# A change to a kernel

A Trainium2 kernel in raw Bass. Each change is traced through the code before it is run; then its result is given, and at the end why.

## The inputs

From the reference program:

~~~python
D_MODEL = 1024
BATCH = 1
SEQ = 256
DEPTH = 2
DEC_BATCH = 8
DEC_SEQ = 4
PAST_LEN = 1024
PAGE_SIZE = 128
N_HEADS_A = 8
HEAD_DIM_A = 64
MOBA_BLOCK = 256
MOBA_TOPK = 3
Q_CHUNK = 16
N_HEADS_R = 4
KEY_DIM_R = 128
VAL_DIM_R = 128
RET_CHUNK = 128
D_FF = 2816
EPS = 1e-6
NEG_INF = -1e30
W_A = N_HEADS_A * HEAD_DIM_A
W_RK = N_HEADS_R * KEY_DIM_R
W_RV = N_HEADS_R * VAL_DIM_R
SPLITS = (W_A, W_A, W_A, W_RK, W_RK, W_RV, W_RV, D_MODEL, D_MODEL)
D_IN = W_A * 3 + W_RK * 2 + W_RV * 2 + D_MODEL * 2
kernel_name = 'moba_retention_macaron_decode_step'
_drawn_inputs = setup_inputs
def setup_inputs(seed: int = 0) -> dict:
    key = jax.random.key(seed)
    ks = jax.random.split(key, 32)
    f32 = jnp.float32
    n_pages = PAST_LEN // PAGE_SIZE
    n_used = DEC_BATCH * n_pages
    n_pool = n_used + max(1, n_used // 4)
    def nrm(k, shape, scale):
        return jax.random.normal(k, shape, f32) * scale
    def gain(k, shape):
        return 1.0 + 0.05 * jax.random.normal(k, shape, f32)
    perm = jax.random.permutation(ks[5], n_pool).astype(jnp.int32)
    return {
        'x_prompt': nrm(ks[0], (BATCH, SEQ, D_MODEL), 1.0),
        'x_sample': nrm(ks[1], (DEC_BATCH, DEC_SEQ, D_MODEL), 1.0),
        'cache_k': nrm(ks[2], (DEPTH, n_pool, PAGE_SIZE, N_HEADS_A, HEAD_DIM_A), 1.0),
        'cache_v': nrm(ks[3], (DEPTH, n_pool, PAGE_SIZE, N_HEADS_A, HEAD_DIM_A), 1.0),
        'state_ret': nrm(ks[4], (DEPTH, DEC_BATCH, N_HEADS_R, KEY_DIM_R, VAL_DIM_R), 1.0),
        'page_table': perm[:n_used].reshape(DEC_BATCH, n_pages),
        'g_ffn1': gain(ks[6], (DEPTH, D_MODEL)),
        'w1_ffn1': nrm(ks[7], (DEPTH, D_MODEL, D_FF), D_MODEL ** -0.5),
        'w3_ffn1': nrm(ks[8], (DEPTH, D_MODEL, D_FF), D_MODEL ** -0.5),
        'w2_ffn1': nrm(ks[9], (DEPTH, D_FF, D_MODEL), D_FF ** -0.5),
        'g_mix': gain(ks[10], (DEPTH, D_MODEL)),
        'w_in': nrm(ks[11], (DEPTH, D_MODEL, D_IN), D_MODEL ** -0.5),
        'g_q': gain(ks[12], (DEPTH, HEAD_DIM_A)),
        'g_k': gain(ks[13], (DEPTH, HEAD_DIM_A)),
        'gn_gain': gain(ks[14], (DEPTH, W_RV)),
        'gn_bias': nrm(ks[15], (DEPTH, W_RV), 0.02),
        'w_pa': nrm(ks[16], (DEPTH, W_A, D_MODEL), W_A ** -0.5),
        'w_pr': nrm(ks[17], (DEPTH, W_RV, D_MODEL), W_RV ** -0.5),
        'w_o': nrm(ks[18], (DEPTH, D_MODEL, D_MODEL), D_MODEL ** -0.5),
        'g_ffn2': gain(ks[19], (DEPTH, D_MODEL)),
        'w1_ffn2': nrm(ks[20], (DEPTH, D_MODEL, D_FF), D_MODEL ** -0.5),
        'w3_ffn2': nrm(ks[21], (DEPTH, D_MODEL, D_FF), D_MODEL ** -0.5),
        'w2_ffn2': nrm(ks[22], (DEPTH, D_FF, D_MODEL), D_FF ** -0.5),
    }
def setup_inputs(seed=0):
    import zlib
    import numpy as np
    out = dict(_drawn_inputs(seed))
    spreads = {}
    factors = {'gn_bias': 6.427, 'g_q': 2.889}
    for name, (base, spread) in spreads.items():
        noise = np.random.default_rng([zlib.crc32(name.encode()), seed]).standard_normal(out[name].shape)
        drawn = base * np.exp(spread * noise) if base else spread * noise
        out[name] = __import__('jax').numpy.asarray(drawn.astype(out[name].dtype))
    for name, factor in factors.items():
        out[name] = (out[name] * factor).astype(out[name].dtype)
    return out
~~~

## The kernel

This version passes the check below. Parts that the changes do not touch are left out, as marked.

~~~python
from contextlib import ExitStack
import math
import numpy as np
import concourse.bass as bass
from concourse import mybir
F32 = mybir.dt.float32
F32R = mybir.dt.float32r
I32 = mybir.dt.int32
ALU = mybir.AluOpType
ACT = mybir.ActivationFunctionType
AX = mybir.AxisListType.X
ds = bass.ds
P = 128
D_MODEL, D_FF, DEPTH = 1024, 2816, 2
SEQ, DEC_BATCH, DEC_SEQ = 256, 8, 4
TS = DEC_BATCH * DEC_SEQ
T = SEQ + TS
PAST, PAGE, N_POOL = 1024, 128, 80
N_PAGES = PAST // PAGE
H_A, D_A = 8, 64
H_R, D_R = 4, 128
# ... lines 22 to 26 left out
CW = 2 * P
# ... lines 28 to 43 left out
    v = layer * SLABS + n
    return v % 4, v // 4
ZQ, ZK, ZV, ZQR, ZKR, ZVR, TOK, ZGR, ZGA, ZN = 0, 4, 8, 12, 16, 20, 24, 40, 44, 52
# ... lines 47 to 53 stand in the diff
    C_AT[_name] = (_at, _n)
    _at += _n
C_N = _at
GL = 3 * KC + 2 * H_R + 2
G_FFN1, G_MIX, G_FFN2, G_GN, G_GB, G_Q, G_K = 0, 8, 16, 24, 28, 32, 33
G_PARTS = ((G_FFN1, KC), (G_MIX, KC), (G_FFN2, KC), (G_GN, H_R), (G_GB, H_R), (G_Q, 1), (G_K, 1))
# ... lines 60 to 63 left out
def constants():
    c = {n: np.zeros((P, w), np.float64) for n, w in C_SHAPES}
    r = np.arange(P)
    c["ident"][:] = np.eye(P)
# ... lines 68 to 70 left out
    c["causal"][:, 0:P] = np.where(d <= 0, d, -1e32)
    d = np.arange(SEQ)[None, :] - (r[:, None] + P)
    c["causal"][:, P:] = np.where(d <= 0, d, -1e32)
    q, h, jb = r % 4, (r // 4) % H_A, r // 32
    s8 = np.array([8.0 * slope(x) for x in h])
    c["pastb"][:] = s8[:, None] * (r[None, :] - q[:, None])
    c["pageb"][:] = s8[:, None] * (P * np.arange(N_PAGES)[None, :] - PAST)
    for g in range(2):
        for t in range(TS):
            ok = (t // 4 == 4 * g + jb) & (t % 4 <= q)
            c["newb"][:, g * TS + t] = np.where(ok, s8 * (t % 4 - q), NEG)
    ks = D_R ** -0.5
    for hh in range(H_R):
        lg = log_decay(hh)
        d = np.arange(SEQ)[None, :] - r[:, None]
        m = np.where(d >= 0, np.exp(lg * np.maximum(d, 0)), 0.0) * ks
        c["decay"][:, hh * SEQ:(hh + 1) * SEQ] = m
        for t in range(2):
            c["kdecay"][:, t * H_R + hh] = np.exp(lg * (SEQ - 1.0 - (t * P + r))) * ks
        c["kdecay"][:, 2 * H_R + hh] = np.exp(lg * (DEC_SEQ - 1.0 - r % 4)) * ks
        i = np.arange(TS)
# ... lines 92 to 98 stand in the diff
    return slabs if slabs <= 2 else 2 * (slabs - 1)
class Signal:
    def __init__(self, sem, per_layer, credit=0, step=1):
        self.sem, self.per_layer, self.credit, self.step = sem, per_layer, credit, step
    def after(self, layer, n):
        return (layer * self.per_layer + (n + self.credit)) * self.step
def trunk(nc, x_prompt, x_sample, cache_k, cache_v, state_ret, page_table, g_ffn1, w1_ffn1, w3_ffn1, w2_ffn1,
# ... lines 106 to 108 left out
    with ctx:
        def sb(name, shape, dt=F32):
            return ctx.enter_context(nc.sbuf_tensor(name, shape, dt))
        def signal(name, per_layer=1, credit=0, step=1):
            return Signal(ctx.enter_context(nc.semaphore(name)), per_layer, credit, step)
# ... lines 114 to 143 left out
        v_tok = over("v_tok", [P, 3, 512], F32, TOK * chunk)
        kd_tok = over("kd_tok", [P, 3, 512], F32, TOK * chunk + 6144)
        vr_tok = over("vr_tok", [P, 3, 512], F32, TOK * chunk + 12288)
        oa_hi = over("oa_hi", [P, 4, T], F32R, ZQ * chunk)
        oa_lo = over("oa_lo", [P, 4, T], F32R, ZK * chunk)
        or_hi = over("or_hi", [P, 4, T], F32R, ZQR * chunk)
        or_lo = over("or_lo", [P, 4, T], F32R, ZKR * chunk)
# ... lines 151 to 153 left out
        k_tok = o_all[:, :, :, :].rearrange("p a c t -> p (a c t)")[:, 0:1536].rearrange("p (t n) -> p t n", t=3)
        oT, orT = o_all[:, 0], o_all[:, 1]
        wk = work[:, :, :].rearrange("p a n -> p (a n)")
        squares = wk[:, 0:KC * T].rearrange("p (c t) -> p c t", c=KC)
        pair_flat = pair_buf[:, :, :, :, :].rearrange("p a b c t -> p (a b c t)")
        qk_squares = pair_flat.rearrange("p (c t) -> p c t", c=8)
        squares_r = pair_flat[:, 0:4 * T].rearrange("p (c t) -> p c t", c=4)
        state_p = pair_flat[:, 4 * T:4 * T + 512].rearrange("p (h e) -> p h e", h=H_R)
# ... lines 162 to 174 stand in the diff
            at, n = C_AT[name]
            return const[:, at + lo:at + (n if hi is None else hi)]
        ident, ones, heads = cst("ident"), cst("ones"), cst("heads")
        ps = ctx.enter_context(nc.psum_tensor("ps", [P, 8, 512], F32))
# ... lines 179 to 202 left out
        tok_act = signal("tok_act", 3)
        tok_dve = signal("tok_dve", 1)
        kv_stored = signal("kv_stored", 4, 0, 16)
        state_loaded = [signal(f"state_loaded{s}", 2, 0, 16) for s in range(2)]
# ... lines 207 to 215 stand in the diff
        ret_dve = signal("ret_dve", H_R)
        gn_mean, gn_cen, gn_sq, gn_var, gn_ln, gn_rstd = (signal(n) for n in ("gn_mean", "gn_cen", "gn_sq", "gn_var", "gn_ln", "gn_rstd"))
        gr_silu, or_done, or_hi_done, or_lo_done = (signal(n) for n in ("gr_silu", "or_done", "or_hi_done", "or_lo_done"))
# ... lines 219 to 255 left out
        def _(sp):
# ... lines 257 to 265 left out
            for layer in range(DEPTH):
# ... lines 267 to 282 left out
                def load_state(h):
                    src = state_ret[ds(layer, 1), :, h, :, :].rearrange("l b d e -> d (l b) e")
                    sp.dma_start(state[:, h % 2], src).then_inc(state_loaded[h % 2].sem, 16)
                def store_state(h):
                    sp.wait_ge(ret_dve.sem, ret_dve.after(layer, h + 1))
                    sp.dma_start(state_sample[ds(layer, 1), :, h, :, :].rearrange("l b d e -> d (l b) e"),
                                 state[:, h % 2]).then_inc(state_stored[h % 2].sem, 16)
# ... lines 290 to 306 left out
                sp.wait_ge(ret_act.sem, ret_act.after(layer, H_R))
# ... lines 308 to 320 left out
        def _(pool):
# ... lines 322 to 324 left out
            for layer in range(DEPTH):
# ... lines 326 to 342 left out
                wait(tok_act, 1)
                pool.dma_start(k_prompt[ds(layer, 1), 0].rearrange("l (t p) h d -> p (l t) (h d)", p=P),
                               k_tok[:, 0:2, :]).then_inc(kv_stored.sem, 16)
                pool.dma_start(k_sample[ds(layer, 1)].rearrange("l b s h d -> (l b s) (h d)"),
                               k_tok[0:TS, 2, :]).then_inc(kv_stored.sem, 16)
                wait(tok_act, 2)
                pool.dma_start(v_prompt[ds(layer, 1), 0].rearrange("l (t p) h d -> p (l t) (h d)", p=P),
                               v_tok[:, 0:2, :]).then_inc(kv_stored.sem, 16)
                pool.dma_start(v_sample[ds(layer, 1)].rearrange("l b s h d -> (l b s) (h d)"),
                               v_tok[0:TS, 2, :]).then_inc(kv_stored.sem, 16)
# ... lines 353 to 359 left out
            pool.dma_start(y_sample.rearrange("b s d -> (b s) d"), stage[0:TS, 2, :]).then_inc(y_stored.sem, 16)
            pool.wait_ge(y_stored.sem, 32)
        @block.scalar
        def _(act):
# ... lines 364 to 373 left out
            for layer in range(DEPTH):
                def hi(q, k, chunks=KC):
# ... lines 376 to 378 left out
                    act.activation(w_hi[:, k % 2, 0:chunks * CW], raw[:, at, 0:chunks * CW], ACT.Copy).then_inc(hi_done.sem, 1)
# ... lines 380 to 396 left out
                def up_hi(f, i, buf):
                    act.wait_ge(up_prod.sem, up_prod.after(layer, f * UP_PAIRS + 1) + i)
                    act.activation(hid_hi[:, ds(i * 2, 2), :], hid_f[:, buf], ACT.Copy).then_inc(hid_hi_done.sem, 1)
# ... lines 400 to 452 left out
                def k_transposed(u, half):
                    if half == 0:
# ... lines 455 to 464 stand in the diff
                        cols = slice(256 * n, min(256 * n + 256, PAST + TS))
                        last = act.activation(S[:, g, cols], S[:, g, cols], ACT.Exp, bias=small[:, g, 8 + n:9 + n],
                                              scale=SCALE_A, accum_out=small[:, g, 16 + n:17 + n])
                    last.then_inc(sm_exp.sem, 1)
                def sample_transposed(g):
                    act.wait_ge(sm_tr.sem, sm_tr.after(layer, g + 1))
                    act.activation(probT[:, g].rearrange("p n r -> p (n r)").rearrange("p (a m) -> p a m", a=2),
                                   ps[:, 2:4, :], ACT.Copy).then_inc(sm_tr_act.sem, 1)
                def heads_out(g):
                    act.wait_ge(pv_tr.sem, pv_tr.after(layer, g + 1))
                    for half in range(2):
                        rows = slice(64 * half, 64 * half + 64)
                        src = ps[rows, 6, :].rearrange("p (c j h q) -> p c j h q", c=4, j=4, q=4)[:, :, :, half, :]
# ... lines 478 to 483 stand in the diff
                def ret_state_p(h):
                    act.wait_ge(ret_out.sem, ret_out.after(layer, h + 1))
                    act.activation(state_p[:, h, :], ps[:, 6, 0:P], ACT.Copy).then_inc(ret_act.sem, 1)
                for u in range(2 * N_PAGES):
                    k_transposed(u, 0)
                    if u % 2 == 0:
# ... lines 490 to 502 stand in the diff
                        hi_, tile = i % 4, i // 4
                        cols = slice(0, P) if tile == 0 else slice(P, 3 * P)
                        last = act.activation(prob_p[hb][:, hi_, cols], prob_p[hb][:, hi_, cols], ACT.Exp,
# ... lines 506 to 508 left out
                def prompt_transposed(hb):
# ... lines 510 to 512 left out
                    act.activation(probT_p[:, :, :].rearrange("p h k -> p (h k)")[:, 0:512], ps[:, 4, :], ACT.Copy).then_inc(pp_tr_act.sem, 1)
                def prompt_out(hb):
                    act.wait_ge(pp_out.sem, pp_out.after(layer, hb + 1))
                    act.activation(oT[:, 2 * hb:2 * hb + 2, 0:SEQ], ps[:, 2 + hb, :].rearrange("p (c t) -> p c t", c=2), ACT.Copy)\
# ... lines 517 to 520 left out
                hi_slab(ZIN + 15)
                sample_transposed(1)
                act.wait_ge(z_done.sem, z_done.after(layer, evicted(14)))
# ... lines 524 to 537 stand in the diff
                act.wait_ge(z_done.sem, z_done.after(layer, evicted(18)))
                act.activation(z[:, ZGA:ZGA + KC, :], z[:, ZGA:ZGA + KC, :], ACT.Sigmoid).then_inc(gates_done.sem, 1)
                prompt_exp(0)
# ... lines 541 to 545 left out
                act.activation(squares_r, ps[:, 2:6, 0:T], ACT.Ln, bias=eps_col, scale=1.0 / D_R).then_inc(gn_ln.sem, 1)
# ... lines 547 to 552 left out
                act.activation(or_hi[:, :, :], orT, ACT.Copy).then_inc(or_hi_done.sem, 1)
# ... lines 554 to 559 left out
                act.activation(oa_hi[:, :, :], oT, ACT.Copy).then_inc(oa_hi_done.sem, 1)
# ... lines 561 to 563 left out
                act.activation(z[:, ZV:ZV + 4, :], z[:, ZV:ZV + 4, :], ACT.Sigmoid)
                act.activation(z[:, ZVR:ZVR + 4, :], z[:, ZVR:ZVR + 4, :], ACT.Sigmoid).then_inc(gates_done.sem, 1)
                def merge_hi(i):
                    act.wait_ge(merged.sem, merged.after(layer, i + 1))
                    act.activation(mg_hi[:, 2 * i:2 * i + 2, :], hid_f[:, i % 2], ACT.Copy).then_inc(mg_hi_done.sem, 1)
# ... lines 569 to 591 left out
            for t in range(3):
                rows = P if t < 2 else TS
                act.activation(stage[0:rows, t, 0:512], ps[0:rows, 2 * t, :], ACT.Copy).then_inc(last_act.sem, 1)
        @block.tensor
        def _(pe):
# ... lines 597 to 601 left out
            for c in range(KC):
                for t in range(3):
                    rows = P if t < 2 else TS
# ... lines 605 to 609 left out
            pe.transpose(ps[:, 0, 0:DEPTH * GL], gain_rows[:, :], ident[0:DEPTH * GL, 0:DEPTH * GL]).then_inc(first_tr.sem, 1)
            pe.wait_ge(gains_done.sem, 1)
            for layer in range(DEPTH):
                def half_slab(q, n, t, bank, hi, lo, k0, chunks, start=True, stop=True):
                    if t == 0:
                        pe.wait_ge(split_done.sem, split_done.after(layer, n + 1) + q * 4)
                    for k in range(chunks):
                        cols = slice(k * CW + t * P, k * CW + t * P + P)
# ... lines 618 to 624 left out
                def slab_by_chunks(n, bank, hi, lo, ready, before):
                    pe.wait_ge(split_done.sem, split_done.after(layer, n + 1))
                    for k in range(KC):
                        if k % 2 == 0:
                            pe.wait_ge(ready.sem, ready.after(layer, before + k // 2 + 1))
                        for t in range(2):
                            cols = slice(k * CW + t * P, k * CW + t * P + P)
# ... lines 632 to 665 left out
                def quarter(m, t, part):
# ... lines 667 to 670 left out
                    for k in range(4 * part, 4 * part + 4):
                        cols = slice(k * CW + t * P, k * CW + t * P + P)
                        last = triple(ps[:, t, 0:T], w_hi[:, m % 2, cols], w_lo[:, slot(layer, ZIN + m)[0], cols],
# ... lines 674 to 681 left out
                def qk_sums(n):
                    pe.wait_ge(qk_sq.sem, qk_sq.after(layer, n + 1))
                    if n:
                        pe.wait_ge(qk_ln.sem, qk_ln.after(layer, n))
# ... lines 686 to 696 stand in the diff
                    pe.wait_ge(kt_act.sem, kt_act.after(layer, 2 * u + half))
                    pe.wait_ge(kt_dve.sem, kt_dve.after(layer, 2 * u + half))
                    for j in range(2):
                        for c in range(4):
                            last = pe.transpose(ps[:, 4 + j, c * P:(c + 1) * P], kv[:, u % 2, 2 * half + j, c * P:(c + 1) * P], ident)
# ... lines 702 to 723 left out
                for u in range(2 * N_PAGES):
# ... lines 725 to 730 left out
                    if u == 2:
                        pe.wait_ge(qk_done.sem, qk_done.after(layer, 2))
                        for g in range(2):
                            for c in range(4):
                                last = pe.matmul(ps[:, 7, g * TS:(g + 1) * TS], q_blocks[:, c, 4 * g:4 * g + 4, :].rearrange("p b n -> p (b n)"),
                                                 z[:, ZK + c, SEQ:T], start=c == 0, stop=c == 3)
# ... lines 737 to 755 stand in the diff
                        pe.wait_ge(tok_act.sem, tok_act.after(layer, 3))
                        pe.wait_ge(sc_read.sem, sc_read.after(layer, 16))
                    else:
                        pe.wait_ge(sm_tr_act.sem, sm_tr_act.after(layer, 1))
                        pe.wait_ge(sm_tr_dve.sem, sm_tr_dve.after(layer, 1))
                    for n in range(N_PAGES):
                        pe.transpose(ps[:, 2 + n // 4, (n % 4) * P:(n % 4 + 1) * P], S[:, g, n * P:(n + 1) * P], ident)
                    pe.transpose(ps[0:TS, 6, 0:P], S[:, g, PAST:PAST + TS], ident).then_inc(sm_tr.sem, 1)
                def value_unit(v):
                    g, n = v // 8, v % 8
                    if n == 0:
# ... lines 767 to 770 left out
                        pe.matmul(ps[:, 7, :], probT_new[:, g, :], v_tok[0:TS, 2, :], start=True, stop=False, skip_group_check=True)
                    for j in range(4):
                        if j % 2 == 0:
                            pe.wait_ge(kv_loaded[n % 2][j // 2].sem, kv_loaded[n % 2][j // 2].after(layer, 8 + v // 2 + 1))
                        rows = slice(32 * j, 32 * j + 32)
                        last = pe.matmul(ps[rows, 7, :], probT[:, g, n, rows], kv[:, n % 2, j, :],
# ... lines 777 to 779 left out
                def values_transposed(g):
# ... lines 781 to 783 left out
                    for c in range(4):
                        last = pe.transpose(ps[:, 6, c * (P - 8):c * (P - 8) + P], o_sample[:, c * P:(c + 1) * P], ident)
                    last.then_inc(pv_tr.sem, 1)
                def ret_inner(h):
                    if h:
                        pe.wait_ge(ret_in.sem, ret_in.after(layer, h))
                    else:
                        pe.wait_ge(sm_tr_act.sem, sm_tr_act.after(layer, 2))
                    kr, qr = z[:, ZKR + h, :], z[:, ZQR + h, :]
# ... lines 793 to 825 stand in the diff
                def prompt_scores(hb):
                    if hb == 0:
                        pe.wait_ge(ret_dve.sem, ret_dve.after(layer, H_R))
                        pe.wait_ge(ret_act.sem, ret_act.after(layer, H_R))
# ... lines 830 to 832 left out
                    for i in (0, 2, 1, 3):
                        h = 4 * hb + i
                        rows = slice(64 * (h % 2), 64 * (h % 2) + 64)
                        q, k = z[rows, ZQ + h // 2, :], z[rows, ZK + h // 2, :]
# ... lines 837 to 842 left out
                        last = pe.matmul(far, q[:, P:SEQ], k[:, 0:SEQ], start=True, stop=True)
# ... lines 844 to 854 left out
                def prompt_out(hb):
                    pe.wait_ge(pp_tr_act.sem, pp_tr_act.after(layer, hb + 1))
                    pe.wait_ge(pp_tr_dve.sem, pp_tr_dve.after(layer, hb + 1))
                    for i in range(4):
                        h = 4 * hb + i
                        out = ps[64 * (i % 2):64 * (i % 2) + 64, 2 + hb, (i // 2) * SEQ:(i // 2 + 1) * SEQ]
                        cols = slice(h * D_A, (h + 1) * D_A)
                        pe.matmul(out[:, 0:P], v_tok[:, 0, cols], probT_p[:, i, 0:P], start=True, stop=True)
                        pe.matmul(out[:, P:SEQ], v_tok[:, 0, cols], probT_p[:, i, P:SEQ], start=True, stop=False)
                        last = pe.matmul(out[:, P:SEQ], v_tok[:, 1, cols], probT_p[:, i, SEQ:384], start=False, stop=True)
                    last.then_inc(pp_out.sem, 1)
                def group_mean():
                    pe.wait_ge(ret_o_read.sem, ret_o_read.after(layer, H_R))
                    pe.wait_ge(pp_biased.sem, pp_biased.after(layer, 1))
                    for h in range(H_R):
                        last = pe.matmul(ps[:, 2 + h, 0:T], ones, orT[:, h, :], start=True, stop=True)
                    last.then_inc(gn_mean.sem, 1)
                def group_var():
                    pe.wait_ge(gn_sq.sem, gn_sq.after(layer, 1))
                    for h in range(H_R):
# ... lines 875 to 886 left out
                value_unit(2)
                ret_inner(0)
# ... lines 889 to 894 stand in the diff
                ret_states(0)
# ... lines 896 to 901 stand in the diff
                quarter(15, 1, 1)
                ret_states(1)
                quarter(16, 0, 0)
# ... lines 905 to 916 stand in the diff
                value_unit(9)
                quarter(17, 1, 0)
# ... lines 919 to 973 left out
            for t in range(3):
                rows = P if t < 2 else TS
# ... lines 976 to 979 left out
        def _(dve):
# ... lines 981 to 1005 left out
            for layer in range(DEPTH):
# ... lines 1007 to 1018 left out
                def x_add(i, slab_n, bank, factor, last_of=None):
                    dve.wait_ge(slab_used.sem, slab_used.after(layer, slab_n + 1 if last_of is None else 0))
                    dve.scalar_tensor_tensor(xT[:, 2 * i:2 * i + 2, :], ps[:, bank:bank + 2, 0:T], factor,
                                             xT[:, 2 * i:2 * i + 2, :], ALU.mult, ALU.add).then_inc(x_done.sem, 1)
# ... lines 1023 to 1037 left out
                def up_gated(f, i, slabs, buf):
                    dve.wait_ge(rms_rstd.sem, rms_rstd.after(layer, 2 * f + 1))
                    dve.wait_ge(slab_used.sem, slab_used.after(layer, slabs + 1) + i * 2)
                    dve.tensor_tensor(silu[:, buf], ps[:, 4 * buf:4 * buf + 2, 0:T], rstd2, ALU.mult).then_inc(up_gate.sem, 1)
                def up_linear(f, i, slabs, buf):
                    dve.wait_ge(slab_used.sem, slab_used.after(layer, slabs + 2) + i * 2)
                    dve.tensor_tensor(hid_f[:, buf], ps[:, 4 * buf + 2:4 * buf + 4, 0:T], rstd2, ALU.mult).then_inc(up_read.sem, 1)
                def up_product(f, i, buf):
                    dve.wait_ge(silu_done.sem, silu_done.after(layer, f * UP_PAIRS + 1) + i)
                    dve.wait_ge(up_read.sem, up_read.after(layer, f * UP_PAIRS + 1) + i)
                    dve.tensor_tensor(hid_f[:, buf], silu[:, buf], hid_f[:, buf], ALU.mult).then_inc(up_prod.sem, 1)
# ... lines 1049 to 1094 left out
                def z_copy(m):
                    dve.wait_ge(slab_used.sem, slab_used.after(layer, ZIN + m + 1))
                    dve.tensor_tensor(z[:, 2 * m:2 * m + 2, :], ps[:, 2 * m:2 * m + 2, 0:T], rstd2, ALU.mult).then_inc(z_done.sem, 1)
                def z_half(m, t):
# ... lines 1099 to 1102 left out
                    dve.tensor_tensor(z[:, z_place(m) + t, :], ps[:, t, 0:T], rstd[:, :], ALU.mult).then_inc(z_done.sem, 1)
                def qk_norm(n, g):
                    dve.wait_ge(qk_rstd.sem, qk_rstd.after(layer, n + 1))
                    dve.scalar_tensor_tensor(z[:, 4 * n:4 * n + 4, :], z[:, 4 * n:4 * n + 4, :], gain[:, g:g + 1], qk_squares[:, 4 * n:4 * n + 4, :],
                                             ALU.mult, ALU.mult).then_inc(qk_done.sem, 1)
# ... lines 1108 to 1119 left out
                for c in range(4):
                    for half in range(2):
                        rows, col = slice(64 * half, 64 * half + 64), 8 * c + 4 * half
                        last = dve.tensor_copy(q_blocks[rows, c, :, col:col + 4],
                                               z[rows, ZQ + c, SEQ:T].rearrange("p (b q) -> p b q", b=8))
# ... lines 1125 to 1135 left out
                def scores_read(u):
                    g, n = u // 8, u % 8
                    dve.wait_ge(sc_done.sem, sc_done.after(layer, u + 1))
                    dve.scalar_tensor_tensor(S[:, g, n * P:(n + 1) * P], ps[:, 6, 0:P], cst("pageb", n, n + 1),
                                             cst("pastb"), ALU.add, ALU.add)
                    dve.tensor_reduce(page_sum[:, g, n:n + 1], ps[:, 6, 0:P], AX, ALU.add).then_inc(sc_read.sem, 1)
                def new_scores_read():
                    dve.wait_ge(new_scores.sem, new_scores.after(layer, 1))
                    dve.tensor_tensor(S[:, :, PAST:PAST + TS], ps[:, 7, 0:2 * TS].rearrange("p (g t) -> p g t", g=2),
                                      cst("newb").rearrange("p (g t) -> p g t", g=2), ALU.add).then_inc(new_read.sem, 1)
                kdecay = cst("kdecay").rearrange("p (t h) -> p t h", t=3)
# ... lines 1147 to 1153 stand in the diff
                    last.then_inc(tok_dve.sem, 1)
                def sample_bias(g):
                    dve.wait_ge(new_read.sem, new_read.after(layer, 1))
# ... lines 1157 to 1161 left out
                    link(dve.scalar_tensor_tensor(score, gate4, least, cst("rank"), ALU.is_equal, ALU.mult))
                    link(dve.tensor_reduce(sg[:, 37:38], score, AX, ALU.max))
                    dve.tensor_scalar(drop[:, 0:4], score, sg[:, 37:38], NEG, ALU.is_equal, ALU.mult)
                    dve.tensor_reduce(bmax[:, 0:4], S[:, g, 0:PAST].rearrange("p (b n) -> p b n", b=4), AX, ALU.max)
                    link(dve.tensor_reduce(bmax[:, 4:5], S[:, g, PAST:PAST + TS], AX, ALU.max))
                    link(dve.tensor_tensor(bmax[:, 0:4], bmax[:, 0:4], drop[:, 0:4], ALU.add))
                    link(dve.tensor_reduce(sg[:, 38:39], bmax, AX, ALU.max))
                    link(dve.tensor_scalar(sg[:, 39:40], sg[:, 38:39], -SCALE_A, None, ALU.mult))
                    dve.tensor_scalar(sg[:, 8:13], drop, sg[:, 39:40], None, ALU.add).then_inc(sm_bias.sem, 1)
                def sample_norm(g):
# ... lines 1172 to 1175 left out
                    dve.tensor_scalar(S[:, g, :], S[:, g, :], sg[:, 23:24], None, ALU.mult).then_inc(sm_norm.sem, 1)
                def sample_transposed(g):
                    dve.wait_ge(sm_tr.sem, sm_tr.after(layer, g + 1))
                    dve.tensor_copy(probT_new[:, g, :], ps[0:TS, 6, 0:P]).then_inc(sm_tr_dve.sem, 1)
# ... lines 1180 to 1195 left out
                def ret_operands(h):
# ... lines 1197 to 1199 left out
                    inn, inn_s = inner[h % 2], inner_s[h % 2]
                    decay = cst("decay", h * SEQ, (h + 1) * SEQ)
                    dve.tensor_tensor(inn[:, 0:SEQ], ps[:, 2, 0:SEQ], decay, ALU.mult)
# ... lines 1203 to 1213 stand in the diff
                    dve.scalar_tensor_tensor(st, st, math.exp(log_decay(h) * DEC_SEQ), ps[:, 4:6, :], ALU.mult, ALU.add)\
                       .then_inc(ret_dve.sem, 1)
                def values_out(g):
# ... lines 1217 to 1220 left out
                def prompt_bias(hb):
                    dve.wait_ge(pp_scores.sem, pp_scores.after(layer, hb + 1))
                    m = mx[:, 8 * hb:8 * hb + 8]
                    for i in range(4):
                        s8 = 8.0 * slope(4 * hb + i)
                        near, far = ps[:, 6, i * P:(i + 1) * P], ps[:, 4 + i % 2, i // 2 * SEQ:(i // 2 + 1) * SEQ]
                        dve.scalar_tensor_tensor(prob_p[hb][:, i, 0:P], cst("causal", 0, P), s8, near, ALU.mult, ALU.add)
                        last = dve.scalar_tensor_tensor(prob_p[hb][:, i, P:384], cst("causal", P), s8, far, ALU.mult, ALU.add)
# ... lines 1229 to 1232 left out
                    dve.tensor_scalar(m, m, -SCALE_A, None, ALU.mult).then_inc(pp_max.sem, 1)
                def prompt_norm(hb):
# ... lines 1235 to 1237 left out
                    dve.tensor_tensor(prob_p[hb][:, :, 0:P], prob_p[hb][:, :, 0:P], m[:, 0:4].unsqueeze(2).to_broadcast([P, 4, P]), ALU.mult)
                    dve.tensor_tensor(prob_p[hb][:, :, P:384], prob_p[hb][:, :, P:384], m[:, 4:8].unsqueeze(2).to_broadcast([P, 4, 2 * P]), ALU.mult)\
# ... lines 1240 to 1246 left out
                def group_center():
                    dve.wait_ge(gn_mean.sem, gn_mean.after(layer, 1))
                    dve.scalar_tensor_tensor(orT, ps[:, 2:6, 0:T], -1.0 / D_R, orT, ALU.mult, ALU.add).then_inc(gn_cen.sem, 1)
                def group_scale():
                    dve.wait_ge(gn_cen.sem, gn_cen.after(layer, 1))
                    dve.wait_ge(gn_rstd.sem, gn_rstd.after(layer, 1))
                    link(dve.tensor_tensor(orT, orT, squares_r, ALU.mult))
                    for h in range(H_R):
                        last = dve.tensor_scalar(orT[:, h, :], orT[:, h, :], gain[:, G_GN + h:G_GN + h + 1], gain[:, G_GB + h:G_GB + h + 1],
                                                 ALU.mult, ALU.add)
                    link(last)
                def group_gate():
                    dve.wait_ge(gr_silu.sem, gr_silu.after(layer, 1))
                    dve.tensor_tensor(orT, orT, z[:, ZGR:ZGR + 4, :], ALU.mult).then_inc(or_done.sem, 1)
# ... lines 1261 to 1272 left out
                lo_slab(ZIN + 14)
                sample_norm(1)
                z_half(13, 1)
# ... lines 1276 to 1301 stand in the diff
                prompt_bias(0)
                z_half(18, 0)
# ... lines 1304 to 1326 left out
                def merge(i):
# ... lines 1328 to 1337 left out
                    dve.tensor_tensor(hid_f[:, i % 2], z[:, a:a + 2, :], ps[:, bank + 2:bank + 4, 0:T], ALU.mult).then_inc(proj_read.sem, 1)
# ... lines 1339 to 1377 left out
            dve.scalar_tensor_tensor(xT[:, KC - 2:KC, :], ps[:, 6:8, 0:T], 0.5, xT[:, KC - 2:KC, :], ALU.mult, ALU.add).then_inc(x_done.sem, 1)
            dve.wait_ge(last_tr.sem, 1)
            for t in range(3):
                rows = P if t < 2 else TS
                dve.tensor_copy(stage[0:rows, t, 512:1024], ps[0:rows, 2 * t + 1, :]).then_inc(last_dve.sem, 1)
# ... lines 1383 to 1398 left out
~~~

## The check

Each version is built for the chip and then run in the instruction-level simulator with its race detector on. The run must end, and the outputs must be finite and agree with the reference within bounds. A version can fail by a data race, a semaphore race, a deadlock, NaN or inf, wrong values, a read of memory that it has not written, or a refusal by the build. The simulator fills memory that was never written with NaN and refuses most reads of bytes that still belong to an earlier tile.

## Change 1, to the kernel above

~~~diff
--- before.py
+++ after.py
@@ -47,7 +47,7 @@
 def z_place(m):
     return 2 * m if m < 12 else 2 * m + (ZGR - 24) if m < 18 else ZV + 2 * (m - 18) if m < 20 else ZVR + 2 * (m - 20)
 C_SHAPES = (("ident", 128), ("ones", 128), ("heads", 128), ("causal", 384), ("pastb", P), ("pageb", N_PAGES), ("newb", 2 * TS),
-            ("decay", H_R * SEQ), ("kdecay", 3 * H_R), ("qdecay", H_R * TS), ("batch", DEC_BATCH),
+            ("decay", H_R * SEQ), ("kdecay", 3 * H_R), ("qdecay", H_R * TS), ("batch", 2), ("pick", 2 * TS),
             ("rank", 4), ("sdecay", H_R * TS))
 C_AT, _at = {}, 0
 for _name, _n in C_SHAPES:
@@ -92,7 +92,10 @@
         c["qdecay"][:, hh * TS:(hh + 1) * TS] = np.exp(lg * (i % 4 + 1.0))[None, :]
         ok = (r[:, None] // 4 == i[None, :] // 4) & (i[None, :] % 4 >= r[:, None] % 4)
         c["sdecay"][:, hh * TS:(hh + 1) * TS] = np.where(ok, np.exp(lg * np.maximum(i[None, :] % 4 - r[:, None] % 4, 0)), 0) * ks
-    c["batch"][:] = (r[:, None] // 4) == np.arange(DEC_BATCH)[None, :]
+    c["batch"][:] = (r[:, None] % TS) // 4 == 2 * (r[:, None] // TS) + np.arange(2)[None, :]
+    for n in range(2):
+        t = np.arange(TS)[None, :]
+        c["pick"][:, n * TS:(n + 1) * TS] = (r[:, None] % TS == t) & (t // 4 == 2 * (r[:, None] // TS) + n)
     c["rank"][:] = np.arange(1, 5)[None, :]
     return np.concatenate([c[n] for n, _ in C_SHAPES], axis=1).astype(np.float32)
 def evicted(slabs):
@@ -162,13 +165,14 @@
         o_sample = pair_flat[:, 4 * T + 512:4 * T + 1024]
         inner = [pair_flat[:, n * 448:n * 448 + 384] for n in range(2)]
         inner_s = [pair_flat[0:TS, n * 448 + 384:n * 448 + 416] for n in range(2)]
+        read_s = pair_flat[:, 896:1152]
         q_dec = [pair_flat[:, n * 448 + 416:n * 448 + 448] for n in range(2)]
         S = attn_s[:, :].rearrange("p (g k) -> p g k", g=2)
         state = attn_s[:, 0:2048].rearrange("p (a b e) -> p a b e", a=2, b=8)
         kT = work[:, :, :].rearrange("p s (j n) -> p s j n", j=4)
         probT = wk[:, 0:2048].rearrange("p (g n r) -> p g n r", g=2, n=N_PAGES)
         probT_new = wk[0:TS, 2048:2304].rearrange("p (g r) -> p g r", g=2)
-        v_masked = wk[0:TS, 2304:3328].rearrange("p (b e) -> p b e", b=8)
+        v_masked = wk[:, 2304:3328].rearrange("p (h n e) -> p h n e", h=H_R, n=2)
         probT_p = wk[:, 2304:3840].rearrange("p (h k) -> p h k", h=4)
         prob_p = [over(f"prob_p{n}", [P, 4, 384], F32, (ZQR * chunk, TOK * chunk + 6144)[n]) for n in range(2)]
         def cst(name, lo=0, hi=None):
@@ -207,9 +211,12 @@
         state_stored = [signal(f"state_stored{s}", 2, 0, 16) for s in range(2)]
         state_p_stored = signal("state_p_stored", 1, 0, 16)
         inner_done = signal("inner_done", H_R)
+        ret_even = signal("ret_even", 2 * H_R)
+        ret_read = signal("ret_read", H_R)
+        ret_read_out = signal("ret_read_out", H_R)
         ret_in = signal("ret_in", H_R)
         ret_o = signal("ret_o", H_R)
-        ret_masked = signal("ret_masked", H_R)
+        ret_masked = signal("ret_masked")
         ret_o_read = signal("ret_o_read", H_R)
         ret_out = signal("ret_out", H_R)
         ret_act = signal("ret_act", H_R)
@@ -455,10 +462,10 @@
                         act.wait_ge(sc_done.sem, sc_done.after(layer, u - 1))
                     act.wait_ge(kv_used.sem, kv_used.after(layer, 2 * u + half + 1))
                     act.activation(kT[:, u % 2, 2 * half, :], ps[:, 4, :], ACT.Copy).then_inc(kt_act.sem, 1)
-                def token_rows(n, tr, tok):
+                def token_rows(rows, tr, tok):
                     act.wait_ge(tr_done.sem, tr_done.after(layer, tr))
                     act.activation(tok[:, 0:2, :], ps[:, 2:4, :], ACT.Copy)
-                    act.activation(tok[0:TS, 2, :], ps[0:TS, 7, :], ACT.Copy).then_inc(tok_act.sem, 1)
+                    act.activation(tok[0:rows, 2, :], ps[0:rows, 7, :], ACT.Copy).then_inc(tok_act.sem, 1)
                 def sample_exp(g):
                     act.wait_ge(sm_bias.sem, sm_bias.after(layer, g + 1))
                     for n in range(5):
@@ -478,6 +485,9 @@
                         last = act.activation(oT[rows, :, SEQ + 16 * g:SEQ + 16 * g + 16].rearrange("p c (j q) -> p c j q", j=4),
                                               src, ACT.Copy)
                     last.then_inc(pv_out.sem, 1)
+                def ret_state_read(h):
+                    act.wait_ge(ret_read.sem, ret_read.after(layer, h + 1))
+                    act.activation(read_s, ps[:, 3, 0:2 * P], ACT.Copy).then_inc(ret_read_out.sem, 1)
                 def ret_output(h):
                     act.wait_ge(ret_o.sem, ret_o.after(layer, h + 1))
                     act.activation(orT[:, h, :], ps[:, 3, 0:T], ACT.Copy).then_inc(ret_o_read.sem, 1)
@@ -490,13 +500,13 @@
                         hi_slab(ZIN + 6 + u // 2)
                     k_transposed(u, 1)
                     if u == 3:
-                        token_rows(0, 1, k_tok)
+                        token_rows(TS, 1, k_tok)
                     if u == 5:
-                        token_rows(1, 2, v_tok)
+                        token_rows(TS, 2, v_tok)
                     if u == 11:
                         sample_exp(0)
                     if u == 14:
-                        token_rows(2, 4, vr_tok)
+                        token_rows(P, 4, vr_tok)
                 def prompt_exp(hb):
                     act.wait_ge(pp_max.sem, pp_max.after(layer, hb + 1))
                     for i in range(8):
@@ -524,14 +534,18 @@
                 act.activation(z[:, ZGR:ZGR + 4, :], z[:, ZGR:ZGR + 4, :], ACT.Silu).then_inc(gr_silu.sem, 1)
                 hi_slab(ZIN + 16)
                 act.wait_ge(kv_stored.sem, kv_stored.after(layer, 4))
+                ret_state_read(0)
                 ret_output(0)
                 ret_state_p(0)
+                ret_state_read(1)
                 ret_output(1)
                 hi_slab(ZIN + 17)
                 ret_state_p(1)
+                ret_state_read(2)
                 ret_output(2)
                 hi_slab(ZIN + 18)
                 ret_state_p(2)
+                ret_state_read(3)
                 ret_output(3)
                 ret_state_p(3)
                 hi_slab(ZIN + 19)
@@ -686,11 +700,15 @@
                     for c in range(4):
                         last = pe.matmul(ps[:, 4 + c, 0:T], heads, qk_squares[:, 4 * n + c, :], start=True, stop=True)
                     last.then_inc(qk_sum.sem, 1)
-                def token_major(zc):
+                def token_major(zc, copies):
                     for c in range(4):
-                        for t in range(3):
-                            rows = P if t < 2 else TS
-                            last = pe.transpose(ps[0:rows, (2, 3, 7)[t], c * P:(c + 1) * P], z[:, zc + c, t * P:t * P + rows], ident)
+                        for t in range(2):
+                            pe.transpose(ps[:, 2 + t, c * P:(c + 1) * P], z[:, zc + c, t * P:(t + 1) * P], ident)
+                        if copies == 1:
+                            last = pe.transpose(ps[0:TS, 7, c * P:(c + 1) * P], z[:, zc + c, SEQ:T], ident)
+                        else:
+                            for j in range(copies):
+                                last = pe.matmul(ps[j * TS:(j + 1) * TS, 7, c * P:(c + 1) * P], z[:, zc + c, SEQ:T], ident, start=True, stop=True)
                     last.then_inc(tr_done.sem, 1)
                 def transposes(u, half):
                     pe.wait_ge(kv_loaded[u % 2][half].sem, kv_loaded[u % 2][half].after(layer, u // 2 + 1))
@@ -737,19 +755,19 @@
                         last.then_inc(new_scores.sem, 1)
                     if u == 3:
                         pe.wait_ge(new_read.sem, new_read.after(layer, 1))
-                        token_major(ZK)
+                        token_major(ZK, 1)
                     if u == 5:
                         pe.wait_ge(z_done.sem, z_done.after(layer, evicted(6)))
                         pe.wait_ge(tok_act.sem, tok_act.after(layer, 1))
-                        token_major(ZV)
+                        token_major(ZV, 1)
                     if u == 10:
                         pe.wait_ge(z_done.sem, z_done.after(layer, evicted(10)))
                         pe.wait_ge(tok_act.sem, tok_act.after(layer, 2))
-                        token_major(ZKR)
+                        token_major(ZKR, 4)
                     if u == 14:
                         pe.wait_ge(z_done.sem, z_done.after(layer, evicted(12)))
                         pe.wait_ge(tok_dve.sem, tok_dve.after(layer, 1))
-                        token_major(ZVR)
+                        token_major(ZVR, 4)
                 def transpose_probs(g):
                     pe.wait_ge(sm_norm.sem, sm_norm.after(layer, g + 1))
                     if g == 0:
@@ -793,33 +811,45 @@
                     pe.matmul(ps[:, 2, 0:256], kr[:, 0:P], qr[:, 0:SEQ], start=True, stop=True)
                     pe.matmul(ps[:, 2, 256:384], kr[:, P:SEQ], qr[:, P:SEQ], start=True, stop=True)
                     pe.matmul(ps[0:TS, 2, 384:384 + TS], kr[:, SEQ:T], qr[:, SEQ:T], start=True, stop=True).then_inc(inner_done.sem, 1)
-                def ret_outputs(h):
+                def ret_state_read(h):
                     pe.wait_ge(ret_in.sem, ret_in.after(layer, h + 1))
                     if h:
                         pe.wait_ge(ret_o_read.sem, ret_o_read.after(layer, h))
+                    pe.wait_ge(state_loaded[h % 2].sem, state_loaded[h % 2].after(layer, h // 2 + 1))
+                    for j in range(4):
+                        last = pe.matmul(ps[j * TS:(j + 1) * TS, 3, 0:2 * P], q_dec[h % 2], state[:, h % 2, 2 * j:2 * j + 2, :],
+                                         start=True, stop=True)
+                    last.then_inc(ret_read.sem, 1)
+                def ret_outputs(h):
+                    pe.wait_ge(ret_in.sem, ret_in.after(layer, h + 1))
+                    pe.wait_ge(ret_read_out.sem, ret_read_out.after(layer, h + 1))
                     cols = slice(h * D_R, (h + 1) * D_R)
-                    inn, inn_s, qd = inner[h % 2], inner_s[h % 2], q_dec[h % 2]
+                    inn, inn_s = inner[h % 2], inner_s[h % 2]
                     pe.matmul(ps[:, 3, 0:P], vr_tok[:, 0, cols], inn[:, 0:P], start=True, stop=True)
                     pe.matmul(ps[:, 3, P:SEQ], vr_tok[:, 0, cols], inn[:, P:SEQ], start=True, stop=False)
                     pe.matmul(ps[:, 3, P:SEQ], vr_tok[:, 1, cols], inn[:, SEQ:384], start=False, stop=True)
                     pe.matmul(ps[:, 3, SEQ:T], vr_tok[0:TS, 2, cols], inn_s, start=True, stop=True, skip_group_check=True)
-                    pe.wait_ge(state_loaded[h % 2].sem, state_loaded[h % 2].after(layer, h // 2 + 1))
-                    for b in range(DEC_BATCH):
-                        last = pe.matmul(ps[:, 3, SEQ + 4 * b:SEQ + 4 * b + 4], state[:, h % 2, b, :], qd[:, 4 * b:4 * b + 4],
+                    for n in range(2):
+                        last = pe.matmul(ps[:, 3, SEQ:T], read_s[:, n * P:(n + 1) * P], cst("pick", n * TS, (n + 1) * TS),
                                          start=False, stop=True, skip_group_check=True)
                     last.then_inc(ret_o.sem, 1)
                 def ret_states(h):
-                    pe.wait_ge(ret_masked.sem, ret_masked.after(layer, h + 1))
+                    pe.wait_ge(ret_masked.sem, ret_masked.after(layer, 1))
                     if h:
                         pe.wait_ge(ret_act.sem, ret_act.after(layer, h))
                         pe.wait_ge(ret_dve.sem, ret_dve.after(layer, h))
                     else:
                         pe.wait_ge(sm_tr_dve.sem, sm_tr_dve.after(layer, 2))
                     cols = slice(h * D_R, (h + 1) * D_R)
-                    for t in range(2):
-                        pe.matmul(ps[:, 6, 0:P], kd_tok[:, t, cols], vr_tok[:, t, cols], start=t == 0, stop=t == 1)
-                    for n in range(2):
-                        last = pe.matmul(ps[:, 4 + n, :], kd_tok[0:TS, 2, cols], v_masked[:, 4 * n:4 * n + 4, :], start=True, stop=True)
+                    for j in (0, 2, 1, 3):
+                        rows = slice(j * TS, (j + 1) * TS)
+                        if j == 1:
+                            for t in range(2):
+                                pe.matmul(ps[:, 6, 0:P], kd_tok[:, t, cols], vr_tok[:, t, cols], start=t == 0, stop=t == 1)
+                            pe.wait_ge(ret_even.sem, ret_even.after(layer, 2 * h + 2))
+                        last = pe.matmul(ps[:, 4 + j // 2, j % 2 * 256:(j % 2 + 1) * 256], kd_tok[rows, 2, cols], v_masked[rows, h, :, :], start=True, stop=True)
+                        if j % 2 == 0:
+                            last.then_inc(ret_even.sem, 1)
                     last.then_inc(ret_out.sem, 1)
                 def score_pieces(i):
                     return ps[:, 6, i * P:(i + 1) * P], ps[:, 4 + i % 2, i // 2 * SEQ:(i // 2 + 1) * SEQ]
@@ -889,6 +919,7 @@
                 quarter(14, 1, 0)
                 quarter(14, 1, 1)
                 value_unit(3)
+                ret_state_read(0)
                 ret_inner(1)
                 ret_outputs(0)
                 quarter(15, 0, 0)
@@ -896,6 +927,7 @@
                 value_unit(4)
                 quarter(15, 0, 1)
                 quarter(15, 1, 0)
+                ret_state_read(1)
                 ret_inner(2)
                 value_unit(5)
                 ret_outputs(1)
@@ -905,12 +937,14 @@
                 value_unit(6)
                 quarter(16, 0, 1)
                 quarter(16, 1, 0)
+                ret_state_read(2)
                 ret_inner(3)
                 value_unit(7)
                 ret_outputs(2)
                 quarter(16, 1, 1)
                 ret_states(2)
                 quarter(17, 0, 0)
+                ret_state_read(3)
                 value_unit(8)
                 quarter(17, 0, 1)
                 ret_outputs(3)
@@ -1147,7 +1181,7 @@
                 def key_rows():
                     dve.wait_ge(tr_done.sem, tr_done.after(layer, 3))
                     for t in range(3):
-                        rows = P if t < 2 else TS
+                        rows = P
                         last = dve.tensor_tensor(kd_tok[0:rows, t, :].rearrange("p (h d) -> p h d", h=H_R),
                                                  ps[0:rows, (2, 3, 7)[t], :].rearrange("p (h d) -> p h d", h=H_R),
                                                  kdecay[0:rows, t, :].unsqueeze(2).to_broadcast([rows, H_R, D_R]), ALU.mult)
@@ -1203,11 +1237,11 @@
                     dve.tensor_tensor(inn[:, SEQ:384], ps[:, 2, SEQ:384], decay[:, 0:P], ALU.mult)
                     dve.tensor_tensor(inn_s, ps[0:TS, 2, 384:384 + TS], cst("sdecay", h * TS, (h + 1) * TS)[0:TS, :], ALU.mult)
                     dve.tensor_tensor(q_dec[h % 2], z[:, ZQR + h, SEQ:T], cst("qdecay", h * TS, (h + 1) * TS), ALU.mult).then_inc(ret_in.sem, 1)
-                def ret_mask(h):
-                    if h:
-                        dve.wait_ge(ret_out.sem, ret_out.after(layer, h))
-                    dve.tensor_tensor(v_masked, vr_tok[0:TS, 2:3, h * D_R:(h + 1) * D_R].to_broadcast([TS, DEC_BATCH, D_R]),
-                                      cst("batch")[0:TS, :].unsqueeze(2).to_broadcast([TS, DEC_BATCH, D_R]), ALU.mult).then_inc(ret_masked.sem, 1)
+                def ret_mask():
+                    for n in range(2):
+                        last = dve.tensor_scalar(v_masked[:, :, n, :], vr_tok[:, 2, :].rearrange("p (h e) -> p h e", h=H_R),
+                                                 cst("batch", n, n + 1), None, ALU.mult)
+                    last.then_inc(ret_masked.sem, 1)
                 def ret_state(h):
                     dve.wait_ge(ret_out.sem, ret_out.after(layer, h + 1))
                     st = state[:, h % 2].rearrange("p b e -> p (b e)").rearrange("p (n m) -> p n m", n=2)
@@ -1276,26 +1310,23 @@
                 sample_transposed(1)
                 lo_slab(ZIN + 15)
                 z_half(14, 0)
-                ret_mask(0)
+                ret_mask()
                 ret_operands(0)
                 z_half(14, 1)
                 ret_operands(1)
                 lo_slab(ZIN + 16)
                 ret_state(0)
                 z_half(15, 0)
-                ret_mask(1)
                 ret_operands(2)
                 z_half(15, 1)
                 lo_slab(ZIN + 17)
                 ret_state(1)
-                ret_mask(2)
                 z_half(16, 0)
                 ret_operands(3)
                 values_out(0)
                 z_half(16, 1)
                 lo_slab(ZIN + 18)
                 ret_state(2)
-                ret_mask(3)
                 z_half(17, 0)
                 ret_state(3)
                 z_half(17, 1)
~~~

### Trace

1. The hunks in order.
   - `C_SHAPES`: `batch` goes from 8 to 2 columns, and `pick` (64 columns) is new.
   - `constants()`: new `batch` and `pick` contents.
   - Views: `read_s = pair_flat[:, 896:1152]`; `v_masked` becomes 128 rows of `wk[:, 2304:3328]` as (h, n, e).
   - Signals: `ret_even` (8 per layer), `ret_read` and `ret_read_out` (4 each) are new; `ret_masked` becomes 1 per layer.
   - ACT: `token_rows` takes a row count; `ret_state_read(h)` copies bank 3 to `read_s`.
   - PE: `token_major(zc, copies)` replicates the sample rows in bank 7; `ret_state_read`, `ret_outputs` and `ret_states` are rewritten, in banks 3, 4, 5 and 6; four calls are added.
   - DVE: `key_rows` covers 128 rows in every tile; `ret_mask()` runs once.

2. Do the constants select the right batches? For row r = 32j + t, `batch[r, n]` is 1 when t // 4 == 2j + n. With j=0 the rows 0..3 have n=0 and rows 4..7 have n=1. With j=3, t=28..31 gives 7 = 6+1, so n=1. `pick[r, n*32 + t']` is 1 when t == t' and t' // 4 == 2j + n. Each t' is met by exactly one pair (j, n). The growth is 58 floats, 232 bytes per partition; the total cannot be formed from the printed lines.

3. Does `read_s` overlap a live view? `inner[1]` is 448..832, `inner_s[1]` 832..864, `q_dec[1]` 864..896. `state_p` starts at 4·288 = 1152. So 896..1152 is free among the retention views. `squares_r` covers 0..1152, but `group_mean` waits `ret_o_read.after(layer, H_R)`, and that count needs `ret_o` of all four heads, which PE posts after its last read of `read_s`. `qk_squares` is read by DVE's `qk_norm` earlier in DVE's order than the `ret_in` that precedes the first write of `read_s`.

4. `v_masked` now spans rows 32..127 too, over `kT` slot 1 (columns 2048..4096). DVE runs `ret_mask()` after `sample_transposed(1)`, which waits `sm_tr` 2. PE posts that after every score matmul, so the `kT` reads are over. `probT_new` ends at 2304. `probT_p` begins at 2304, but it is filled only after `prompt_scores(0)`, which waits `ret_dve` and `ret_act` at `H_R`. The columns are those used before, and the ordering covers all rows.

5. Who writes rows 32..127 of bank 7 before they are read? `token_major(ZKR, 4)` and `(ZVR, 4)` run, for j = 0..3, `pe.matmul(ps[j * TS:(j + 1) * TS, 7, ...], z[:, zc + c, SEQ:T], ident, start=True, stop=True)`: a [128,32] stationary times identity gives [32,128], the transposed rows. Output starts are 0, 32, 64, 96, which the Trainium skill's TensorE page allows as column tiles. Each matmul clears only its own quadrant's bits and no data. c runs 0..3, so all 512 columns are written. The increment sits on c=3, j=3, and matmuls complete in program order.

6. Readers of that bank: `key_rows` waits `tr_done` 3 and takes 128 rows; `kdecay` t=2 was filled for all r by `r % 4`, and (32j+t) % 4 = t % 4. `token_rows(P, 4, vr_tok)` waits `tr_done` 4. The u=10 overwrite waits `tok_act` 2, and u=14 waits `tok_dve` 1. `kd_tok` and `vr_tok` are declared [P, 3, 512], so rows 32..127 exist. `k_tok` and `v_tok` still copy only TS rows, as their transposes write. That closes the uninitialised-read question.

7. `ret_mask()` has no wait of its own. The input `vr_tok` comes from ACT's `tok_act` 3. PE's `transpose_probs(0)` waits `tok_act.after(layer, 3)` before `sm_tr`, which DVE has waited. The scalar is a [P,1] fp32 column, the input [P,4,128], the output [P,4,128] with a step of 256. Legal in SBUF.

8. `ret_states(h)`, order j = 0, 2, 1, 3. j=0 writes bank 4 columns 0..255 from row tile 0, j=2 bank 5 columns 0..255 from row tile 64. Could j=1 (row tile 32, bank 4) collide with j=0? The Trainium skill's PSUM page says two row tiles writing one bank × quadrant collide. Between them stands `pe.wait_ge(ret_even.sem, ret_even.after(layer, 2 * h + 2))`: for h=0, layer 0 the value is 2, for h=3 it is 8, for layer 1, h=0 it is 10. Both increments are issued earlier on PE, so there is no self-deadlock. j=1 goes to bank 4 and j=3 to bank 5, different banks. j=1's `start=True` clears bits, not j=0's data.

9. Contents: block j, n is batch 2j+n at bank 4 + j//2, column (j%2)·256 + n·128, matching `st`'s (n m) split with m=512. Operands at rows 96 are an allowed row tile. Bank 6 is untouched until after `ret_act`, or `sm_tr_dve` 2 for h=0.

10. `ret_state_read(h)` writes `ps[j*32:(j+1)*32, 3, 0:256]`. For h=0 bank 3 last held probabilities; `ret_inner(0)` on PE already waited `sm_tr_act` 2. For h≥1 it waits `ret_o_read` h. `ret_outputs` waits `ret_read_out` h+1 before overwriting bank 3. No read of bank 3 is left unordered.

11. Accumulation in `ret_outputs`: columns 256..287 begin with `start=True` from `inn_s`, then two `start=False` matmuls of `read_s` with `pick` add. The sum over r of `read_s[r, n*128+e]·pick[r, t]` takes one row per t, batch t//4. Right values, and all 128 rows of `read_s` are finite and written.

12. Reuse: ACT overwrites `read_s` for h+1 after `ret_read` h+2, which PE posts after `ret_outputs(h)`. PE's order is read 0, inner 1, outputs 0, states 0, read 1, inner 2, outputs 1, states 1, read 2, inner 3, outputs 2, states 2, read 3, outputs 3. `q_dec[0]` is rewritten by `ret_operands(2)`; the guards at its head are left out. If it waits `inner_done` 3, `ret_inner(2)` follows both reads. `ret_state(h)` rewrites `state` after `ret_out` h+1, which is behind the read.

13. Is there a new cycle, since `ret_outputs` now waits on ACT? outputs 0 needs ACT past `hi_slab(ZIN + 16)`, whose `w_hi` buffer is freed by `quarter(14, 1, 1)`, earlier on PE. outputs 1 needs ACT's `ret_state_p(0)`: `ret_states(0)` is earlier. outputs 2 needs `hi_slab(ZIN + 17)` and `ret_state_p(1)`: `quarter(15, 1, 1)` and `ret_states(1)` are earlier. outputs 3 needs `hi_slab(ZIN + 18)` and `ret_state_p(2)`: `quarter(16, 1, 1)` and `ret_states(2)` are earlier. read 3 needs `ret_in` 4, whose DVE predecessors need `ret_states(1)` and `quarter(16, 0, 1)`, both earlier.

14. `state_loaded` is now awaited sooner. read 3 stands before `value_unit(8)`; the reload needs `store_state(1)`, so `ret_dve` 2, from `ret_states(1)`. SP's queue order around it is left out, so a load stuck behind one that needs `value_unit(8)` cannot be excluded, but no printed line shows it.

15. Weighing: masks, layouts, counts and tile collisions all close on printed lines. The riskiest new access is the write of bank 4 by row tile 32 after row tile 0, closed by the `ret_even` wait. What remains includes the guards at the head of `ret_operands`, the builder's acceptance of operands starting at partition 96, and SP's unseen order. The forecast is a pass.

Verdict before the run: it passes the check (chance of passing: 78 in 100).

### Result

The version passed the check. It also gave the right result on a Trainium2 chip.

## Why change 1 passed

A near version failed with a data race:

~~~text
PsumBankConflict: PSUM bank conflict (core 0): PE WRITE(ps) and the earlier PE WRITE(ps) both use PSUM bank 4, partitions 0-31, and nothing orders them: the earlier instruction is PE instruction #2999 and engine PE is only synchronized with PE instructions through #2975. PSUM collision: two Tensor Engine matmuls from different row tiles (stationary operands at SBUF partitions 0 and 32, tiling mode 32x128) write the same PSUM bank quadrant (partitions 0-127 and 0-127) without ordering. The PE array runs different row tiles of one tiling mode concurrently; on trn2 this is NRT error 1004 (PSUM_COLLISION) at 4 or more fp32 columns per matmul and silently wrong sums at 1-2 columns.
[cut]
~~~

From that version to this one:

~~~diff
--- before.py
+++ after.py
@@ -212,4 +212,5 @@
         state_p_stored = signal("state_p_stored", 1, 0, 16)
         inner_done = signal("inner_done", H_R)
+        ret_even = signal("ret_even", 2 * H_R)
         ret_read = signal("ret_read", H_R)
         ret_read_out = signal("ret_read_out", H_R)
@@ -841,9 +842,13 @@
                         pe.wait_ge(sm_tr_dve.sem, sm_tr_dve.after(layer, 2))
                     cols = slice(h * D_R, (h + 1) * D_R)
-                    for t in range(2):
-                        pe.matmul(ps[:, 6, 0:P], kd_tok[:, t, cols], vr_tok[:, t, cols], start=t == 0, stop=t == 1)
                     for j in (0, 2, 1, 3):
                         rows = slice(j * TS, (j + 1) * TS)
+                        if j == 1:
+                            for t in range(2):
+                                pe.matmul(ps[:, 6, 0:P], kd_tok[:, t, cols], vr_tok[:, t, cols], start=t == 0, stop=t == 1)
+                            pe.wait_ge(ret_even.sem, ret_even.after(layer, 2 * h + 2))
                         last = pe.matmul(ps[:, 4 + j // 2, j % 2 * 256:(j % 2 + 1) * 256], kd_tok[rows, 2, cols], v_masked[rows, h, :, :], start=True, stop=True)
+                        if j % 2 == 0:
+                            last.then_inc(ret_even.sem, 1)
                     last.then_inc(ret_out.sem, 1)
                 def score_pieces(i):
~~~

The riskiest place is `ret_states`. Its stationary operand `kd_tok[rows, 2, cols]` uses 32 rows, so j=0 sits on the row tile at partition 0 and j=1 on the one at 32. Both write bank `4 + j // 2` = 4, in columns 0..255 and 256..511. Disjoint columns do not help: the Trainium skill's PSUM page says two TensorE writes from different row tiles into one bank × quadrant collide, and leaves the ordering to software.

The line that holds it is `pe.wait_ge(ret_even.sem, ret_even.after(layer, 2 * h + 2))`. j=0 and j=2 each increment `ret_even`, so j=1 and j=3 start only after both have completed; this covers the pair 64/96 in bank 5 too.

The near version issued the same j order (0, 2, 1, 3) without that wait. Its message names bank 4, stationary partitions 0 and 32, and "only synchronized with PE instructions through #2975" against the earlier #2999: likely the j=0 and j=1 matmuls. Putting j=2 between them did not count as order. The fix also moves the bank 6 matmuls between the two pairs, but the wait gives the order. The next head's j=0 is covered by `ret_dve`.

The trace in hindsight. The forecast was right. Step 8 decided it: it asked whether j=1 could collide with j=0 in bank 4 and closed that on the `ret_even` wait. Its values 2, 8 and 10 recount correctly with two increments per head and eight per layer. Step 12 left the guards at the head of `ret_operands` open, and step 14 left SP's queue order open; both rested on left-out lines. The pass settles them for this run, as it does the builder's acceptance of operands starting at partition 96, raised in step 15. The chip run agrees.

To carry over. When a matmul is split by contraction rows into 32-row tiles, list the PSUM bank and quadrant of each output. Any two row tiles of one tiling mode that share one need a completion wait or an explicit drain between them, even with disjoint columns and another matmul in between.
